# A change to a kernel

A Trainium2 kernel in raw Bass. Each change is traced through the code before it is run; then its result is given, and at the end why.

## The inputs

From the reference program:

~~~python
D_MODEL = 2048
BATCH = 1
SEQ = 256
DEPTH = 1
N_ATTN_HEADS = 8
HEAD_DIM = 128
D_ATTN = N_ATTN_HEADS * HEAD_DIM
D_CONV = D_MODEL - D_ATTN
D_MIX = D_ATTN + D_CONV
D_IN = 3 * D_ATTN + 2 * D_CONV
DILATED_BRANCHES = ((128, 1), (512, 4), (2048, 16))
BLK = 128
CONV_WIDTH = 31
D_FF = ((-(-8 * D_MODEL // 3) + 255) // 256) * 256
D_PLE = 256
EPS = 1e-6
kernel_name = "hymba_dilated_attn_conformer_conv_hybrid"
_drawn_inputs = setup_inputs
def setup_inputs(seed: int = 0) -> dict:
    key = jax.random.key(seed)
    ks = jax.random.split(key, 20)
    def nrm(k, shape, scale):
        return jax.random.normal(k, shape, jnp.float32) * scale
    def gain(k, n):
        return 1.0 + 0.02 * jax.random.normal(k, (DEPTH, n), jnp.float32)
    return {
        "x": nrm(ks[0], (BATCH, SEQ, D_MODEL), 1.0),
        "p": nrm(ks[1], (DEPTH, BATCH, SEQ, D_PLE), 1.0),
        "g_mix": gain(ks[2], D_MODEL),
        "w_in": nrm(ks[3], (DEPTH, D_MODEL, D_IN), D_MODEL ** -0.5),
        "w_dw": nrm(ks[4], (DEPTH, CONV_WIDTH, 1, D_CONV), CONV_WIDTH ** -0.5),
        "b_dw": nrm(ks[5], (DEPTH, D_CONV), 0.02),
        "g_conv_ln": gain(ks[6], D_CONV),
        "b_conv_ln": nrm(ks[7], (DEPTH, D_CONV), 0.02),
        "w_out": nrm(ks[8], (DEPTH, D_MIX, D_MODEL), D_MIX ** -0.5),
        "g_ffn": gain(ks[9], D_MODEL),
        "w_gate": nrm(ks[10], (DEPTH, D_MODEL, D_FF), D_MODEL ** -0.5),
        "w_up": nrm(ks[11], (DEPTH, D_MODEL, D_FF), D_MODEL ** -0.5),
        "w_down": nrm(ks[12], (DEPTH, D_FF, D_MODEL), D_FF ** -0.5),
        "g_ple": gain(ks[13], D_MODEL),
        "w_pgate": nrm(ks[14], (DEPTH, D_MODEL, D_MODEL), D_MODEL ** -0.5),
        "b_pgate": nrm(ks[15], (DEPTH, D_MODEL), 0.02),
        "w_ple": nrm(ks[16], (DEPTH, D_PLE, D_MODEL), D_PLE ** -0.5),
        "g_final": 1.0 + 0.02 * jax.random.normal(ks[17], (D_MODEL,), jnp.float32),
    }
def setup_inputs(seed=0):
    import zlib
    import numpy as np
    out = dict(_drawn_inputs(seed))
    spreads = {}
    factors = {'g_mix': 5.547,
     'b_dw': 10.19,
     'g_conv_ln': 18.975,
     'b_conv_ln': 19.963,
     'g_ffn': 4.358,
     'g_ple': 64.0,
     'b_pgate': 64.0,
     'g_final': 8.0}
    for name, (base, spread) in spreads.items():
        noise = np.random.default_rng([zlib.crc32(name.encode()), seed]).standard_normal(out[name].shape)
        drawn = base * np.exp(spread * noise) if base else spread * noise
        out[name] = __import__('jax').numpy.asarray(drawn.astype(out[name].dtype))
    for name, factor in factors.items():
        out[name] = (out[name] * factor).astype(out[name].dtype)
    return out
~~~

## The kernel

This version passes the check below. Parts that the changes do not touch are left out, as marked.

~~~python
import concourse.bass as bass
from concourse import mybir
from contextlib import ExitStack
F32 = mybir.dt.float32
F32R = mybir.dt.float32r
I32 = mybir.dt.int32
ALU = mybir.AluOpType
ACT = mybir.ActivationFunctionType
AX = mybir.AxisListType
P = 128
T = 256
TT = T // P
D = 2048
KC = D // P
NP = 512
HEADS, DH = 8, 128
D_ATTN = HEADS * DH
D_CONV = D - D_ATTN
CC = D_CONV // P
TAPS = 31
PAD = TAPS - 1
D_FF = 5632
FP = D_FF // NP
D_PLE = 256
EPS = 1e-6
SCALE = float(DH) ** -0.5
NEG = -1e30
IN0 = 0
IN_PANELS = ["cv0", "cg0", "cv1", "cg1", "q0", "k0", "v0", "q1", "k1", "v1"]
IN_COLUMN = {"q": 0, "k": D_ATTN, "v": 2 * D_ATTN, "cv": 3 * D_ATTN, "cg": 3 * D_ATTN + D_CONV}
WO_A = IN0 + 8 * len(IN_PANELS)
# ... lines 32 to 35 left out
LOOPS = FP - 1
PER_LOOP = 24
PLE0 = LOOP0 + PER_LOOP * LOOPS
# ... lines 39 to 41 left out
RAW = 4
SLOTS = 4
AHEAD = SLOTS
LAST = END - 8
POOL_UNTIL = WO_C
Q_WO_A, Q_WO_B, Q_WO_C = 10, 14, 18
Q_DOWN = 22
# ... lines 49 to 59 stand in the diff
def lo_count(m, it=0):
    if by_pool(m):
        return m // 4 + 1
# ... lines 63 to 68 left out
def hybrid_decoder_layer(nc, x, p, g_mix, w_in, w_dw, b_dw, g_conv_ln, b_conv_ln, w_out, g_ffn,
# ... lines 70 to 77 left out
    with ExitStack() as ctx:
        def sb(name, shape, dt=F32):
            return ctx.enter_context(nc.sbuf_tensor(name, shape, dt))
        def sem(name):
            return ctx.enter_context(nc.semaphore(name))
# ... lines 83 to 92 left out
        ident = sb("ident", [P, P])
        mean_w = sb("mean_w", [P, P])
        par = sb("par", [P, N_PAR])
        taps = sb("taps", [P, CC, 32])
        rb = sb("rb", [P, T])
        count = sb("count", [P, 384])
# ... lines 99 to 107 stand in the diff
        rden = sb("rden", [P, HEADS, TT])
        arena = sb("arena", [P, 11504])
        def part(at, *shape):
# ... lines 111 to 115 left out
        qT, kT = part(0, 4, T), part(1024, 4, T)
        v_sb = part(2048, TT, D_ATTN)
        u = part(4096, CC, PAD + T)
        conv = part(6384, CC, T)
        masked = part(8432, 2, 384)
# ... lines 121 to 126 stand in the diff
        branches = part(9584, 384)
        p_raw = part(6384, TT, D_PLE)
        taps_raw = part(6896, D_CONV)
        par_raw = part(7920, P)
        swish = part(0, TT, NP)
        act = part(1024, TT, NP)
        gate_p = part(0, TT, NP)
        pw = part(2048, TT, D)
        b_rows = part(6144, D)
        gf_rows = part(8192, D)
# ... lines 137 to 143 stand in the diff
        spare_lo = oT_lo[:, :, :].rearrange("p (s k a) t -> p s k (a t)", k=2, a=2)
        def slot_of(m):
            if LAST <= m < LAST + 4:
                return spare_hi[:, m - LAST], spare_lo[:, m - LAST]
            return w_hi[:, m % SLOTS], w_lo[:, m % SLOTS]
        def slot_free(engine, m, it=0):
# ... lines 150 to 157 left out
        par_loaded, small_loaded, rows_loaded = sem("par_loaded"), sem("small_loaded"), sem("rows_loaded")
        out_stored = [sem(f"out_stored{i}") for i in range(2 * TT)]
        hi_ready, lo_ready, lo_ready_pool = sem("hi_ready"), sem("lo_ready"), sem("lo_ready_pool")
        half_done = sem("half_done")
        panel_read = sem("panel_read")
        consts_ready, ident_ready, pad_ready, dist_ready = sem("consts_ready"), sem("ident_ready"), sem("pad_ready"), sem("dist_ready")
        par_turned, par_ready = sem("par_turned"), sem("par_ready")
        small_turned, taps_ready, pleT_hi_ready, pleT_ready = sem("small_turned"), sem("taps_ready"), sem("pleT_hi_ready"), sem("pleT_ready")
# ... lines 166 to 180 stand in the diff
        block = ctx.enter_context(nc.Block())
        @block.sync
        def _(sp):
            def load(n, src, it=0, dst=None):
                if n >= RAW:
                    last = 2 * (n - RAW) + 1
                    if by_pool(last):
                        sp.wait_ge(lo_ready, lo_count(last - 1))
                        sp.wait_ge(lo_ready_pool, lo_count(last))
# ... lines 190 to 195 stand in the diff
                for k in range(4):
                    if n < 4:
                        cols = slice(n * NP, (n + 1) * NP)
                        sp.dma_start(h[:, :, cols], x_rows[:, :, cols]).then_inc(x_loaded[n], 16)
                    load(n, w_in_v[:, 4 * k:4 * k + 4, column:column + NP])
# ... lines 201 to 239 left out
        def _(pool):
# ... lines 241 to 249 left out
            def root(norm, order, tiles=slice(0, TT)):
                if order == 0:
                    pool.wait_ge(consts_ready, 2)
                pool.wait_ge(msq_ready, order + 1)
                nc.gpsimd.tensor_tensor(rstd[:, norm, tiles], msq[:, norm, tiles], power[:, tiles], ALU.pow).then_inc(rstd_ready, 1)
            def split_lo(m):
                pool.wait_ge(hi_ready, m + 1)
                slot_free(pool, m)
                rows = slice(2 * (m % 2), 2 * (m % 2) + 2)
                nc.gpsimd.tensor_tensor(w_lo[:, m % SLOTS], w_raw[:, (m // 2) % RAW, rows],
                                        w_hi[:, m % SLOTS].bitcast(F32), ALU.subtract).then_inc(lo_ready_pool, 1)
# ... lines 261 to 271 stand in the diff
                for t in range(TT):
# ... lines 273 to 279 stand in the diff
                sc.wait_ge(raw_ready[(m // 2) % RAW], 16 * (m // 2 // RAW + 1) + 48 * it)
                slot_free(sc, m, it)
                rows = slice(2 * (m % 2), 2 * (m % 2) + 2)
                nc.scalar.activation(slot_of(m)[0], w_raw[:, (m // 2) % RAW, rows], ACT.Copy).then_inc(hi_ready, 1)
# ... lines 284 to 291 left out
            def gain_hi(norm, g_at, c, banks):
                sc.wait_ge(hT_done, 4 * norm + c + 1)
                for k in range(4):
                    ins = nc.scalar.activation(nT_hi[:, 4 * c + k], banks[k // 2][:, (k % 2) * T:(k % 2 + 1) * T],
                                               ACT.Identity, scale=par[:, g_at + 4 * c + k:g_at + 4 * c + k + 1])
                ins.then_inc(nT_hi_ready, 1)
            def exps(hd):
                sc.wait_ge(ntop_ready, hd + 1)
                if hd >= 2:
# ... lines 301 to 321 stand in the diff
                if m == 6:
# ... lines 323 to 341 stand in the diff
                    for i in range(4):
# ... lines 343 to 355 stand in the diff
                                             ACT.Copy).then_inc(convT_hi_ready, 1)
                for c in range(4):
                    if m == WO_C + 4 * (c + 1) + 1:
                        sc.wait_ge(panel_read, Q_WO_C + c + 1)
# ... lines 360 to 372 left out
            def sigmoid_gate(c, tiles=range(TT)):
                for t in tiles:
                    sc.wait_ge(gate_in, 2 * c + t + 1)
                    nc.scalar.activation(gate_p[:, t], gate_p[:, t], ACT.Sigmoid).then_inc(gate_p_ready, 1)
# ... lines 377 to 383 stand in the diff
                for t in range(PER_LOOP):
                    if t == 2:
                        act_hi(it)
                    if t == 8:
                        sc.wait_ge(act_ready, it + 1)
# ... lines 389 to 395 stand in the diff
                    for c in range(m - PLE0 - 2, m - PLE0):
                        for t in range(TT):
                            ins = nc.scalar.activation(pw[:, t, c * NP:(c + 1) * NP], PLE_BANKS[c][t][:, :], ACT.Copy)
                        ins.then_inc(pw_ready, 1)
                for c in range(4):
                    if m == DOWN0 + 3 + 2 * c:
                        sc.wait_ge(panel_read, Q_DOWN_LAST + c + 1)
# ... lines 403 to 405 left out
                for c in range(3):
                    if m == PG0 + 8 * (c + 1):
                        sigmoid_gate(c)
                    if m == PG0 + 8 * (c + 1) + 3:
                        sc.wait_ge(h_ready, c + 1)
                        sum_squares(3, c)
                for i in splits_at(m):
                    split_hi(i)
            for t in range(TT):
# ... lines 415 to 421 stand in the diff
        @block.vector
        def _(ve):
            def split_lo(m, it=0):
                ve.wait_ge(hi_ready, m + 1 + PER_LOOP * it)
                slot_free(ve, m, it)
                rows = slice(2 * (m % 2), 2 * (m % 2) + 2)
                hi, lo = slot_of(m)
                nc.vector.tensor_tensor(lo, w_raw[:, (m // 2) % RAW, rows], hi.bitcast(F32), ALU.subtract).then_inc(lo_ready, 1)
            def gain_lo(norm, g_at, c, banks):
                ve.wait_ge(nT_hi_ready, 4 * norm + c + 1)
                for k in range(4):
                    ins = nc.vector.scalar_tensor_tensor(
                        nT_lo[:, 4 * c + k], banks[k // 2][:, (k % 2) * T:(k % 2 + 1) * T],
                        par[:, g_at + 4 * c + k:g_at + 4 * c + k + 1], nT_hi[:, 4 * c + k].bitcast(F32),
                        ALU.mult, ALU.subtract)
                ins.then_inc(nT_ready, 1)
            def mean_square(norm, order):
                ve.wait_ge(sq_ready, 8 * (norm + 1))
                nc.vector.reduce_sum(msq[:, norm], sq[:, norm], axis=AX.X).then_inc(sum_ready, 1)
                ve.wait_ge(sum_ready, norm + 1)
                nc.vector.tensor_scalar(msq[:, norm], msq[:, norm], 1.0 / D, EPS, ALU.mult, ALU.add).then_inc(msq_ready, 1)
            def along_tokens(n):
                return rb[:, :].unsqueeze(1).broadcast_to([P, n, T])
            def add_panel(q, c, done, it=0):
                ve.wait_ge(half_done, done + PER_LOOP * it)
                for t in range(TT):
                    cols = slice(c * NP, (c + 1) * NP)
                    ins = nc.vector.tensor_tensor(h[:, t, cols], pair_of(q)[t][:, :], h[:, t, cols], ALU.add)
                ins.then_inc(panel_read, 1)
            def conv_ops(m):
                for g, (first, end) in enumerate(CONV_STEPS):
# ... lines 453 to 470 stand in the diff
                    ve.wait_ge(dist_ready, 2)
                    nc.vector.tensor_scalar(dist4, dist, 3, None, ALU.bitwise_and).then_inc(mask_step, 1)
# ... lines 473 to 479 left out
                if m == 7:
                    ve.wait_ge(mask_step, 5)
                    nc.vector.scalar_tensor_tensor(count[:, :], dist, 0.0, branches, ALU.is_ge, ALU.mult).then_inc(mask_step, 1)
                    ve.wait_ge(mask_step, 6)
                    nc.vector.tensor_scalar(mask[:, :], count[:, :], 0.0, NEG, ALU.is_equal, ALU.mult).then_inc(mask_step, 1)
            def row_max(hd):
# ... lines 486 to 491 stand in the diff
                    ins = nc.vector.tensor_tensor_reduce(
                        out=masked[:, hd % 2, lo:hi], in0=ps[4 + hd % 2][:, lo:hi], in1=mask[:, lo:hi],
# ... lines 494 to 500 stand in the diff
                    ins = nc.vector.tensor_tensor_reduce(
                        out=prob[:, hd % 2, lo:hi], in0=prob[:, hd % 2, lo:hi], in1=count[:, lo:hi],
                        scale=1.0, scalar=0.0, op0=ALU.mult, op1=ALU.add, accum_out=den[:, hd, t:t + 1])
# ... lines 504 to 547 stand in the diff
                                            pleT_hi[:, :, :].bitcast(F32), ALU.subtract).then_inc(pleT_ready, 1)
                if m == 7:
                    mean_square(0, 0)
# ... lines 551 to 560 stand in the diff
                        ve.wait_ge(gate_c_ready, g + 1)
# ... lines 562 to 576 stand in the diff
                        if m == start + halves * (c + 1):
                            if q > Q_WO_A:
                                ve.wait_ge(panel_read, q + c - 3)
                            add_panel(q + c, c, m)
                for c in range(4):
# ... lines 582 to 606 stand in the diff
                                                oT_hi[:, HEADS + 4 * i:HEADS + 4 * i + 4].bitcast(F32), ALU.subtract).then_inc(convT_ready, 1)
            def swiglu(j, done):
                ve.wait_ge(half_done, done)
# ... lines 610 to 624 left out
            with ve.Fori(0, LOOPS) as it:
# ... lines 626 to 636 left out
                ve.wait_ge(panel_read, Q_DOWN + 4 * it)
                add_panel(Q_DOWN + 3, 3, LOOP0 + PER_LOOP, it)
            def gate_input(c, tiles=range(TT)):
                if c:
# ... lines 641 to 647 stand in the diff
            def gated_input(c, tiles=range(TT)):
                cols = slice(c * NP, (c + 1) * NP)
                for t in tiles:
                    ve.wait_ge(gate_p_ready, 2 * c + t + 1)
                    nc.vector.tensor_tensor(gate_p[:, t], gate_p[:, t], pw[:, t, cols], ALU.mult).then_inc(gated, 1)
                for t in tiles:
                    ve.wait_ge(gated, 2 * c + t + 1)
# ... lines 655 to 661 stand in the diff
                        ve.wait_ge(panel_read, Q_DOWN_LAST + c - 3)
                        add_panel(Q_DOWN_LAST + c, c, m)
# ... lines 664 to 670 stand in the diff
                        gate_input(c)
                    if m == PG0 + 8 * (c + 1) + 1:
# ... lines 673 to 675 left out
            for t in range(TT):
# ... lines 677 to 680 left out
                nc.vector.reduce_sum(msq[:, 3, t:t + 1], sq[:, 3, t], axis=AX.X).then_inc(sum_ready, 1)
                ve.wait_ge(sum_ready, 3 + t + 1)
# ... lines 683 to 689 stand in the diff
        @block.tensor
        def _(pe):
            def arrived(m, it=0):
                pe.wait_ge(lo_ready_pool if by_pool(m) else lo_ready, lo_count(m, it))
            def tokens_by_columns(m, banks, x_hi, x_lo, first, last, it=0):
                arrived(m, it)
                s = m % SLOTS
                for k in range(2):
                    for t in range(TT):
                        rows = slice(t * P, (t + 1) * P)
# ... lines 700 to 704 left out
            def columns_by_tokens(m, banks, x_hi, x_lo, first, last):
                arrived(m)
                s = m % SLOTS
                for k in range(2):
                    for c in range(4):
                        dst = banks[c // 2][:, (c % 2) * T:(c % 2 + 1) * T]
# ... lines 711 to 739 left out
            def values(hd):
# ... lines 741 to 748 left out
                nc.tensor.matmul(ps[7][:, P:T], v_sb[:, 1, cols], probT[:, b, 2 * P:3 * P], start=False, stop=True).then_inc(o_done, 1)
            def spread(norm, bank, at):
                for t in range(TT):
                    ins = nc.tensor.matmul(bank[:, at + t * P:at + (t + 1) * P], rstd[:, norm, t:t + 1].broadcast_to([P, P]),
# ... lines 753 to 769 stand in the diff
                            ins = nc.tensor.transpose(ps[3][:, at:at + P], p_raw[:, t, k * P:(k + 1) * P], ident[:, :])
                    ins.then_inc(small_turned, 1)
                if m < 8 and m % 2 == 0:
                    pe.wait_ge(nT_ready, m // 2 + 1)
                if m == 9:
                    pe.wait_ge(rstd_ready, 1)
# ... lines 776 to 781 left out
                for hd in range(HEADS):
                    if m == SCORES_AT[hd]:
                        scores(hd)
                    if m == TURN_AT[hd]:
                        turn_probs(hd)
                    if m == VALUES_AT[hd]:
                        values(hd)
# ... lines 789 to 809 stand in the diff
                    pe.wait_ge(convT_ready, 2)
                if m == WO_B:
                    pe.wait_ge(oT_ready, HEADS)
                for c in range(4):
                    if m == WO_C + 4 * (c + 1) + 2:
                        pe.wait_ge(panel_read, Q_WO_C + c + 1)
# ... lines 816 to 819 left out
            def turn_last(c):
# ... lines 821 to 823 left out
                else:
                    pe.wait_ge(pw_ready, 4)
                turn_h(2, c, LOW[0])
            def turn_act(j):
                pe.wait_ge(act_ready, j + 1)
# ... lines 829 to 836 stand in the diff
                if k == 0 and q >= 2:
                    pe.wait_ge(panel_read, q - 1)
                product = tokens_by_columns if IN_PANELS[q][0] == "v" else columns_by_tokens
                rows = slice(2 * k, 2 * k + 2)
                product(m, pair_of(q), nT_hi[:, rows], nT_lo[:, rows], k == 0, k == 7)
            for q0, start, halves, k0 in ((Q_WO_A, WO_A, 2, 0), (Q_WO_B, WO_B, 2, 4), (Q_WO_C, WO_C, 4, HEADS)):
                for c in range(4):
                    for k in range(halves):
# ... lines 845 to 848 left out
                        rows = slice(k0 + 2 * k, k0 + 2 * k + 2)
                        tokens_by_columns(m, pair_of(q0 + c), oT_hi[:, rows], oT_lo[:, rows], k == 0, k == halves - 1)
            for m in range(FFN0, LOOP0):
# ... lines 852 to 855 left out
                rows = slice(2 * k, 2 * k + 2)
                tokens_by_columns(m, LOW[(m - FFN0) // 8], nT_hi[:, rows], nT_lo[:, rows], k == 0, k == 7)
            with pe.Fori(0, LOOPS) as it:
                pe.wait_ge(swish_ready, it + 1)
                for k in range(8):
                    if k == 2:
                        turn_act(it)
                    rows = slice(2 * k, 2 * k + 2)
                    tokens_by_columns(LOOP0 + k, LOW[0], nT_hi[:, rows], nT_lo[:, rows], k == 0, k == 7, it)
                pe.wait_ge(act_ready, it + 1)
                for k in range(8):
                    rows = slice(2 * k, 2 * k + 2)
                    tokens_by_columns(LOOP0 + 8 + k, LOW[1], nT_hi[:, rows], nT_lo[:, rows], k == 0, k == 7, it)
                pe.wait_ge(actT_ready, it + 1)
                for c in range(4):
                    pe.wait_ge(panel_read, Q_DOWN + c - 1 + 4 * it)
                    for k in range(2):
                        rows = slice(2 * k, 2 * k + 2)
                        tokens_by_columns(LOOP0 + 16 + 2 * c + k, pair_of(Q_DOWN + c), oT_hi[:, rows], oT_lo[:, rows], k == 0, k == 1, it)
# ... lines 875 to 883 stand in the diff
                    for f in range(2):
                        if c == 1 and k == 0 and f == 1:
                            pe.wait_ge(pw_ready, 1)
                        for t in range(TT):
                            rows = slice(t * P, (t + 1) * P)
                            dst = PLE_BANKS[2 * c + f][t][:, :]
                            nc.tensor.matmul(dst, pleT_hi[:, k, rows], w_hi[:, m % SLOTS, f], start=k == 0, stop=False)
                            nc.tensor.matmul(dst, pleT_hi[:, k, rows], w_lo[:, m % SLOTS, f], start=False, stop=False)
                            ins = nc.tensor.matmul(dst, pleT_lo[:, k, rows], w_hi[:, m % SLOTS, f], start=False, stop=k == 1)
                    ins.then_inc(half_done, 1)
            pe.wait_ge(actT_ready, FP)
            for c in range(4):
                pe.wait_ge(panel_read, Q_DOWN_LAST + c - 1)
                if c == 1:
                    pe.wait_ge(pw_ready, 2)
                for k in range(2):
                    if k == 0 and c >= 2:
                        turn_last(c - 2)
                    rows = slice(2 * k, 2 * k + 2)
                    tokens_by_columns(DOWN0 + 2 * c + k, pair_of(Q_DOWN_LAST + c), oT_hi[:, rows], oT_lo[:, rows], k == 0, k == 1)
            for c in range(3):
                if c < 2:
                    pe.wait_ge(panel_read, Q_PG + c - 1)
                else:
                    pe.wait_ge(gate_in, 2 * (c - 1))
                for k in range(8):
# ... lines 910 to 913 left out
                    rows = slice(2 * k, 2 * k + 2)
                    tokens_by_columns(PG0 + 8 * c + k, pair_of(Q_PG + c), nT_hi[:, rows], nT_lo[:, rows], k == 0, k == 7)
            pe.wait_ge(gate_in, 4)
            for t in range(TT):
                for m in range(LAST, END):
                    if t == 0:
                        arrived(m)
                    hi, lo = slot_of(m)
# ... lines 922 to 944 left out
~~~

## The check

Each version is built for the chip and then run in the instruction-level simulator with its race detector on. The run must end, and the outputs must be finite and agree with the reference within bounds. A version can fail by a data race, a semaphore race, a deadlock, NaN or inf, wrong values, a read of memory that it has not written, or a refusal by the build. The simulator fills memory that was never written with NaN and refuses most reads of bytes that still belong to an earlier tile.

## Change 1, to the kernel above

~~~diff
--- before.py
+++ after.py
@@ -49,11 +49,11 @@
 Q_DOWN_LAST = Q_DOWN + 4 * LOOPS
 Q_PG = Q_DOWN_LAST + 4
 SCORES_AT = {h: (49 + 2 * h if h < 4 else 73 + 2 * (h - 4)) for h in range(HEADS)}
-TURN_AT = {h: SCORES_AT[h] + 3 for h in range(HEADS)}
-VALUES_AT = {h: (58 + 2 * h if h < 4 else 82 + h - 4) for h in range(HEADS)}
-CONV_STEPS = [(17, 51), (51, 85)]
-CONV_OPS = 4 * TAPS
-MEAN_AT, VAR_AT, SPREAD_AT = 86, 89, 91
+TURN_AT = {h: SCORES_AT[h] + 4 for h in range(HEADS)}
+VALUES_AT = {h: (60 + 3 * h if h < 4 else 80 + 2 * (h - 4) if h < 7 else 85) for h in range(HEADS)}
+CONV_STEPS = [(18, 51), (51, 84)]
+CONV_OPS = 4 * (TAPS - 1)
+MEAN_AT, VAR_AT, SCALE_AT = 85, 88, 90
 G_MIX, G_FFN, G_PLE, B_DW, G_LN, B_LN, N_PAR = 0, 16, 32, 48, 56, 64, 72
 def by_pool(m):
     return m < POOL_UNTIL and m % 4 == 3
@@ -99,9 +99,11 @@
         mask = sb("mask", [P, 384])
         junk = sb("junk", [P, NP])
         sq = sb("sq", [P, 4, TT, 4])
-        msq = sb("msq", [P, 5, TT])
-        rstd = sb("rstd", [P, 5, TT])
-        power = sb("power", [P, TT])
+        msq = sb("msq", [P, 4, TT])
+        rstd = sb("rstd", [P, 4, TT])
+        power = sb("power", [P, T])
+        warm = sb("warm", [P, TT])
+        q_scale = sb("q_scale", [P, TT])
         top = sb("top", [P, HEADS, TT])
         ntop = sb("ntop", [P, HEADS, TT])
         den = sb("den", [P, HEADS, TT])
@@ -121,6 +123,7 @@
         prob = part(9200, 2, 384)
         probT = part(9968, 4, 384)
         gate_c = part(9968, 4, T)
+        pair_sum = sb("pair_sum", [P, 2, T])
         dist = part(8432, 384).bitcast(I32)
         dist4 = part(8816, 384).bitcast(I32)
         dist16 = part(9200, 384).bitcast(I32)
@@ -137,7 +140,7 @@
         ps = [ctx.enter_context(nc.psum_tensor(f"ps{i}", [P, NP], F32)) for i in range(8)]
         LOW = [(ps[0], ps[1]), (ps[2], ps[3])]
         HIGH = [(ps[4], ps[5]), (ps[6], ps[7])]
-        PLE_BANKS = [LOW[0], HIGH[1], LOW[1], LOW[0]]
+        PLE_BANKS = [LOW[0], LOW[1], HIGH[1], LOW[0]]
         def pair_of(q):
             return LOW[q % 2] if q < Q_DOWN else HIGH[q % 2]
         spare_hi = oT_hi[:, :, :].rearrange("p (s k a) t -> p s k (a t)", k=2, a=2)
@@ -166,15 +169,16 @@
         mask_step = sem("mask_step")
         hT_done, nT_hi_ready, nT_ready = sem("hT_done"), sem("nT_hi_ready"), sem("nT_ready")
         sq_ready, sum_ready, msq_ready, rstd_ready = sem("sq_ready"), sem("sum_ready"), sem("msq_ready"), sem("rstd_ready")
-        rb_spread, rb_ready = sem("rb_spread"), sem("rb_ready")
+        rb_spread, rb_ready, q_scale_ready = sem("rb_spread"), sem("rb_ready"), sem("q_scale_ready")
         gate_c_ready, u_ready = sem("gate_c_ready"), sem("u_ready")
-        conv_step = sem("conv_step")
-        mean_ready, centered, dev_squared, var_ready = sem("mean_ready"), sem("centered"), sem("dev_squared"), sem("var_ready")
-        ln_spread, ln_scaled, ln_silu, convT_hi_ready, convT_ready = sem("ln_spread"), sem("ln_scaled"), sem("ln_silu"), sem("convT_hi_ready"), sem("convT_ready")
+        conv_step, tap0_ready, conv_added = sem("conv_step"), sem("tap0_ready"), sem("conv_added")
+        mean_ready, centered, dev_squared, dev_added, var_ready = sem("mean_ready"), sem("centered"), sem("dev_squared"), sem("dev_added"), sem("var_ready")
+        var_eps_ready, ln_rstd_ready, ln_scaled, ln_silu, convT_hi_ready, convT_ready = sem("var_eps_ready"), sem("ln_rstd_ready"), sem("ln_scaled"), sem("ln_silu"), sem("convT_hi_ready"), sem("convT_ready")
         scores_ready, masked_ready, ntop_ready, exp_ready = sem("scores_ready"), sem("masked_ready"), sem("ntop_ready"), sem("exp_ready")
         den_ready, rden_ready, prob_ready = sem("den_ready"), sem("rden_ready"), sem("prob_ready")
         probT_turned, probT_ready, o_done, oT_hi_ready, oT_ready = sem("probT_turned"), sem("probT_ready"), sem("o_done"), sem("oT_hi_ready"), sem("oT_ready")
         h_ready = sem("h_ready")
+        table_loaded = sem("table_loaded")
         swish_ready, act_ready, actT_turned, actT_hi_ready, actT_ready = sem("swish_ready"), sem("act_ready"), sem("actT_turned"), sem("actT_hi_ready"), sem("actT_ready")
         pw_ready, gate_in, gate_p_ready, gated = sem("pw_ready"), sem("gate_in"), sem("gate_p_ready"), sem("gated")
         hg_ready, y_left_ready, y_right_ready, last_done = sem("hg_ready"), sem("y_left_ready"), sem("y_right_ready"), sem("last_done")
@@ -190,6 +194,7 @@
                     else:
                         sp.wait_ge(lo_ready, lo_count(last, it))
                 sp.dma_start(w_raw[:, n % RAW] if dst is None else dst, src).then_inc(raw_ready[n % RAW], 16)
+            sp.dma_start(par_raw[0:KC, :], g_mix[0].rearrange("(r c) -> r c", c=P)).then_inc(par_loaded, 16)
             n = 0
             for panel in IN_PANELS:
                 column = IN_COLUMN[panel[:-1]] + NP * int(panel[-1])
@@ -261,11 +266,20 @@
             for m in range(3, POOL_UNTIL, 4):
                 if m == AHEAD + 7:
                     root(0, 0)
-                if m == AHEAD + SPREAD_AT:
-                    root(4, 1)
+                if m == AHEAD + 51:
+                    pool.wait_ge(conv_step, CONV_OPS)
+                    nc.gpsimd.tensor_tensor(pair_sum[:, :, :], conv[:, 0:2], conv[:, 2:4], ALU.add).then_inc(conv_added, 1)
+                if m == AHEAD + MEAN_AT + 2:
+                    for i in range(2):
+                        pool.wait_ge(dev_squared, 2 * i + 2)
+                        nc.gpsimd.tensor_tensor(u[:, 4 * i:4 * i + 2, 0:T], u[:, 4 * i:4 * i + 2, 0:T],
+                                                u[:, 4 * i + 2:4 * i + 4, 0:T], ALU.add).then_inc(dev_added, 1)
                 split_lo(m)
-            root(1, 2)
-            root(2, 3)
+                if m == AHEAD + MEAN_AT + 2:
+                    pool.wait_ge(var_eps_ready, 1)
+                    nc.gpsimd.tensor_tensor(rb[:, :], rb[:, :], power[:, :], ALU.pow).then_inc(ln_rstd_ready, 1)
+            root(1, 1)
+            root(2, 2)
             pool.wait_ge(rows_loaded, 32)
             for c in range(3):
                 pool.wait_ge(sq_ready, 8 * 3 + 2 * (c + 1))
@@ -273,7 +287,7 @@
                     cols = slice(c * NP, (c + 1) * NP)
                     nc.gpsimd.tensor_tensor(h[:, t, cols], h[:, t, cols], gf_rows[:, cols], ALU.mult).then_inc(hg_ready, 1)
             for t in range(TT):
-                root(3, 4 + t, slice(t, t + 1))
+                root(3, 3 + t, slice(t, t + 1))
         @block.scalar
         def _(sc):
             def split_hi(m, it=0):
@@ -301,21 +315,43 @@
                     sc.wait_ge(probT_turned, hd - 1)
                 for lo, hi, t in ((0, P, 0), (P, 384, 1)):
                     ins = nc.scalar.activation(prob[:, hd % 2, lo:hi], masked[:, hd % 2, lo:hi], ACT.Exp,
-                                               scale=SCALE, bias=ntop[:, hd, t:t + 1])
+                                               scale=q_scale[:, t:t + 1], bias=ntop[:, hd, t:t + 1])
                 ins.then_inc(exp_ready, 1)
-            for at, v, rows in ((G_MIX, g_mix, KC), (G_FFN, g_ffn, KC), (G_PLE, g_ple, KC),
-                                (B_DW, b_dw, CC), (G_LN, g_conv_ln, CC), (B_LN, b_conv_ln, CC)):
-                sc.dma_start(par_raw[at:at + rows, :], v[0].rearrange("(r c) -> r c", c=P)).then_inc(par_loaded, 16)
+            def divide(hd):
+                sc.wait_ge(rden_ready, hd + 1)
+                for lo, hi, t in ((0, P, 0), (P, 384, 1)):
+                    ins = nc.scalar.activation(prob[:, hd % 2, lo:hi], prob[:, hd % 2, lo:hi], ACT.Copy,
+                                               scale=rden[:, hd, t:t + 1])
+                ins.then_inc(prob_ready, 1)
+            sc.wait_ge(consts_ready, 2)
+            nc.scalar.activation(warm[:, :], power[:, 0:TT], ACT.Copy).then_inc(table_loaded, 1)
             sc.wait_ge(par_ready, 1)
             gain_hi(0, G_MIX, 0, HIGH[0])
             for m in range(AHEAD):
+                if m == 2:
+                    gain_hi(0, G_MIX, 1, HIGH[1])
                 split_hi(m)
                 if m == 0:
+                    for at, v, rows in ((G_FFN, g_ffn, KC), (G_PLE, g_ple, KC), (B_DW, b_dw, CC),
+                                        (G_LN, g_conv_ln, CC), (B_LN, b_conv_ln, CC)):
+                        sc.dma_start(par_raw[at:at + rows, :], v[0].rearrange("(r c) -> r c", c=P)).then_inc(small_loaded, 16)
                     sc.dma_start(taps_raw[0:TAPS, :], w_dw[0, :, 0, :]).then_inc(small_loaded, 16)
                     sc.dma_start(p_raw[:, :, :], p_rows).then_inc(small_loaded, 16)
+            def take_panel(q):
+                kind, g = IN_PANELS[q][0], int(IN_PANELS[q][-1])
+                sc.wait_ge(half_done, 8 * (q + 1))
+                if IN_PANELS[q] == "q1":
+                    sc.wait_ge(scores_ready, 4)
+                for b in range(2):
+                    bank = pair_of(q)[b]
+                    if kind == "v":
+                        ins = nc.scalar.activation(v_sb[:, b, g * NP:(g + 1) * NP], bank[:, :], ACT.Copy, scale=rstd[:, 0, b:b + 1])
+                    else:
+                        ins = nc.scalar.activation(qT[:, 2 * b:2 * b + 2], bank[:, :].rearrange("p (c t) -> p c t", c=2), ACT.Copy)
+                ins.then_inc(panel_read, 1)
             def step(m):
                 for c in range(4):
-                    if c and m == 2 * c - 1:
+                    if c >= 2 and m == 2 * c - 2:
                         gain_hi(0, G_MIX, c, HIGH[c % 2])
                     if m == 2 * c:
                         sum_squares(0, c)
@@ -323,19 +359,31 @@
                     sc.wait_ge(small_turned, 1)
                     nc.scalar.activation(pleT_hi[:, :, :], ps[3][:, :].rearrange("p (k t) -> p k t", k=2),
                                          ACT.Copy).then_inc(pleT_hi_ready, 1)
+                if 8 < m <= WO_A and m % 8 == 0 and IN_PANELS[m // 8 - 1][0] in "qv":
+                    take_panel(m // 8 - 1)
                 for g in range(2):
+                    if m == CONV_STEPS[g][0]:
+                        sc.wait_ge(u_ready, g + 1)
+                        sc.wait_ge(pad_ready, 1)
+                        sc.wait_ge(taps_ready, 1)
+                        for c in range(4 * g, 4 * g + 4):
+                            ins = nc.scalar.activation(conv[:, c], u[:, c, 0:T], ACT.Identity, scale=taps[:, c, 0:1],
+                                                       bias=par[:, B_DW + c:B_DW + c + 1])
+                        ins.then_inc(tap0_ready, 1)
                     if m == 16 * (g + 1):
                         sc.wait_ge(panel_read, 2 * g + 2)
                         nc.scalar.activation(gate_c[:, :, :], gate_c[:, :, :], ACT.Sigmoid).then_inc(gate_c_ready, 1)
                 for hd in range(HEADS):
-                    if m == SCORES_AT[hd]:
+                    if m == SCORES_AT[hd] + 1:
                         exps(hd)
-                    if m == TURN_AT[hd]:
+                    if m == SCORES_AT[hd] + 3:
+                        divide(hd)
+                    if m == TURN_AT[hd] + 1:
                         sc.wait_ge(probT_turned, hd + 1)
                         if hd >= 4:
                             sc.wait_ge(o_done, hd - 3)
                         nc.scalar.activation(probT[:, hd % 4], ps[6][:, 0:384], ACT.Copy).then_inc(probT_ready, 1)
-                    if m == VALUES_AT[hd]:
+                    if m == VALUES_AT[hd] + 1:
                         sc.wait_ge(o_done, hd + 1)
                         nc.scalar.activation(oT_hi[:, hd], ps[7][:, 0:T], ACT.Copy).then_inc(oT_hi_ready, 1)
                 if m == MEAN_AT + 1:
@@ -343,13 +391,13 @@
                         sc.wait_ge(centered, i + 1)
                         nc.scalar.activation(u[:, 2 * i:2 * i + 2, 0:T], conv[:, 2 * i:2 * i + 2],
                                              ACT.Square).then_inc(dev_squared, 1)
-                if m == SPREAD_AT + 1:
+                if m == SCALE_AT + 1:
                     for c in range(CC):
                         if c % 2 == 0:
                             sc.wait_ge(ln_scaled, c // 2 + 1)
                         nc.scalar.activation(conv[:, c], conv[:, c], ACT.Silu, scale=par[:, G_LN + c:G_LN + c + 1],
                                              bias=par[:, B_LN + c:B_LN + c + 1]).then_inc(ln_silu, 1)
-                if m == SPREAD_AT + 2:
+                if m == SCALE_AT + 2:
                     for i in range(2):
                         sc.wait_ge(ln_silu, 4 * i + 4)
                         nc.scalar.activation(oT_hi[:, HEADS + 4 * i:HEADS + 4 * i + 4], conv[:, 4 * i:4 * i + 4],
@@ -377,7 +425,7 @@
             for m in range(IN0, LOOP0):
                 step(m)
                 if m == FFN0 + 8:
-                    sc.wait_ge(rstd_ready, 3)
+                    sc.wait_ge(rstd_ready, 2)
                     swish_of(m)
                 split_hi(m + AHEAD)
             with sc.Fori(0, LOOPS) as it:
@@ -389,7 +437,7 @@
                         swish_of(LOOP0 + 8 + PER_LOOP * it)
                     split_hi(LOOP0 + t + AHEAD, it)
             for m in range(PLE0, END):
-                if m == PLE0 + 2:
+                if m == PLE0 + 1:
                     act_hi(LOOPS)
                 if m in (PLE0 + 2, PLE0 + 4):
                     sc.wait_ge(half_done, m)
@@ -415,7 +463,7 @@
                 sigmoid_gate(3, [t])
                 sc.wait_ge(h_ready, 3 + t + 1)
                 sum_squares(3, 3, [t])
-                sc.wait_ge(rstd_ready, 5 + t)
+                sc.wait_ge(rstd_ready, 4 + t)
                 sc.wait_ge(hg_ready, 6 + t + 1)
                 cols = slice(D // 2, D)
                 nc.scalar.activation(h[:, t, cols], h[:, t, cols], ACT.Identity, scale=rstd[:, 3, t:t + 1]).then_inc(y_right_ready, 1)
@@ -453,18 +501,13 @@
                     if first <= m < end:
                         n = end - first
                         for i in range(CONV_OPS * (m - first) // n, CONV_OPS * (m - first + 1) // n):
-                            tap, c = i // 4, 4 * g + i % 4
+                            tap, c = i // 4 + 1, 4 * g + i % 4
                             if i == 0:
-                                ve.wait_ge(u_ready, g + 1)
-                                ve.wait_ge(pad_ready, 1)
-                            src = u[:, c, tap:tap + T]
-                            if tap == 0:
-                                ins = nc.vector.tensor_scalar(conv[:, c], src, taps[:, c, 0:1],
-                                                              par[:, B_DW + c:B_DW + c + 1], ALU.mult, ALU.add)
-                            else:
+                                ve.wait_ge(tap0_ready, g + 1)
+                            if i >= 4:
                                 ve.wait_ge(conv_step, CONV_OPS * g + i - 3)
-                                ins = nc.vector.scalar_tensor_tensor(conv[:, c], src, taps[:, c, tap:tap + 1],
-                                                                     conv[:, c], ALU.mult, ALU.add)
+                            ins = nc.vector.scalar_tensor_tensor(conv[:, c], u[:, c, tap:tap + T], taps[:, c, tap:tap + 1],
+                                                                 conv[:, c], ALU.mult, ALU.add)
                             ins.then_inc(conv_step, 1)
             def mask_steps(m):
                 if m == 5:
@@ -486,6 +529,7 @@
                 ve.wait_ge(scores_ready, hd + 1)
                 if hd == 0:
                     ve.wait_ge(mask_step, 7)
+                    ve.wait_ge(q_scale_ready, 1)
                 if hd >= 2:
                     ve.wait_ge(exp_ready, hd - 1)
                 for lo, hi, t in ((0, P, 0), (P, 384, 1)):
@@ -494,7 +538,7 @@
                         scale=1.0, scalar=3 * NEG, op0=ALU.add, op1=ALU.max, accum_out=top[:, hd, t:t + 1])
                 ins.then_inc(masked_ready, 1)
                 ve.wait_ge(masked_ready, hd + 1)
-                nc.vector.tensor_scalar(ntop[:, hd], top[:, hd], -SCALE, None, ALU.mult).then_inc(ntop_ready, 1)
+                nc.vector.scalar_tensor_tensor(ntop[:, hd], top[:, hd], -1.0, q_scale[:, :], ALU.mult, ALU.mult).then_inc(ntop_ready, 1)
             def normalise(hd):
                 ve.wait_ge(exp_ready, hd + 1)
                 for lo, hi, t in ((0, P, 0), (P, 384, 1)):
@@ -504,44 +548,38 @@
                 ins.then_inc(den_ready, 1)
                 ve.wait_ge(den_ready, hd + 1)
                 nc.vector.reciprocal(rden[:, hd], den[:, hd]).then_inc(rden_ready, 1)
-                ve.wait_ge(rden_ready, hd + 1)
-                for lo, hi, t in ((0, P, 0), (P, 384, 1)):
-                    ins = nc.vector.tensor_scalar(prob[:, hd % 2, lo:hi], prob[:, hd % 2, lo:hi],
-                                                  rden[:, hd, t:t + 1], None, ALU.mult)
-                ins.then_inc(prob_ready, 1)
             def take_panel(q):
                 name = IN_PANELS[q]
                 kind, g = name[:-1], int(name[-1])
                 ve.wait_ge(half_done, 8 * (q + 1))
                 if q == 0:
                     ve.wait_ge(rb_ready, 1)
-                if name == "q1":
+                if name == "k1":
                     ve.wait_ge(scores_ready, 4)
                 if name == "cg1":
                     ve.wait_ge(u_ready, 1)
                 for b in range(2):
-                    bank = pair_of(q)[b]
-                    if kind == "v":
-                        ins = nc.vector.tensor_scalar(v_sb[:, b, g * NP:(g + 1) * NP], bank[:, :], rstd[:, 0, b:b + 1], None, ALU.mult)
-                    else:
-                        dst = {"q": qT[:, 2 * b:2 * b + 2], "k": kT[:, 2 * b:2 * b + 2], "cg": gate_c[:, 2 * b:2 * b + 2],
-                               "cv": u[:, 4 * g + 2 * b:4 * g + 2 * b + 2, PAD:PAD + T]}[kind]
-                        ins = nc.vector.tensor_tensor(dst, bank[:, :].rearrange("p (c t) -> p c t", c=2), along_tokens(2), ALU.mult)
+                    dst = {"k": kT[:, 2 * b:2 * b + 2], "cg": gate_c[:, 2 * b:2 * b + 2],
+                           "cv": u[:, 4 * g + 2 * b:4 * g + 2 * b + 2, PAD:PAD + T]}[kind]
+                    ins = nc.vector.tensor_tensor(dst, pair_of(q)[b][:, :].rearrange("p (c t) -> p c t", c=2), along_tokens(2), ALU.mult)
                 ins.then_inc(panel_read, 1)
             ve.wait_ge(par_turned, 1)
-            nc.vector.tensor_copy(par[:, :], ps[3][:, 0:N_PAR]).then_inc(par_ready, 1)
+            nc.vector.tensor_copy(par[:, 0:KC], ps[3][:, 0:KC]).then_inc(par_ready, 1)
             ve.wait_ge(par_ready, 1)
             gain_lo(0, G_MIX, 0, HIGH[0])
             for m in range(AHEAD):
+                if m == 2:
+                    gain_lo(0, G_MIX, 1, HIGH[1])
                 if not by_pool(m):
                     split_lo(m)
             def step(m):
-                for c in range(1, 4):
-                    if m == 2 * c - 1:
+                for c in range(2, 4):
+                    if m == 2 * c - 2:
                         gain_lo(0, G_MIX, c, HIGH[c % 2])
                 if m == 6:
                     ve.wait_ge(small_turned, 1)
-                    nc.vector.tensor_copy(taps[:, :, 0:TAPS], ps[2][:, 0:CC * 32].rearrange("p (c k) -> p c k", k=32)[:, :, 0:TAPS]).then_inc(taps_ready, 1)
+                    nc.vector.tensor_copy(taps[:, :, 0:TAPS], ps[2][:, 0:CC * 32].rearrange("p (c k) -> p c k", k=32)[:, :, 0:TAPS])
+                    nc.vector.tensor_copy(par[:, KC:N_PAR], ps[2][:, T + KC:T + N_PAR]).then_inc(taps_ready, 1)
                 if m == 7:
                     ve.wait_ge(pleT_hi_ready, 1)
                     nc.vector.tensor_tensor(pleT_lo[:, :, :], ps[3][:, :].rearrange("p (k t) -> p k t", k=2),
@@ -551,10 +589,11 @@
                 mask_steps(m)
                 if m == 9:
                     ve.wait_ge(rb_spread, 1)
+                    nc.vector.tensor_scalar(q_scale[:, :], rstd[:, 0], SCALE, None, ALU.mult).then_inc(q_scale_ready, 1)
                     nc.vector.tensor_copy(rb[:, :], ps[6][:, 0:T]).then_inc(rb_ready, 1)
                 if m == 10:
                     take_panel(0)
-                if 8 < m <= WO_A and m % 8 == 0:
+                if 8 < m <= WO_A and m % 8 == 0 and IN_PANELS[m // 8 - 1][0] in "ck":
                     take_panel(m // 8 - 1)
                 for g in range(2):
                     if m == 16 * (g + 1) + 1:
@@ -562,15 +601,15 @@
                         ve.wait_ge(panel_read, 2 * g + 2)
                         nc.vector.tensor_tensor(u[:, 4 * g:4 * g + 4, PAD:PAD + T], u[:, 4 * g:4 * g + 4, PAD:PAD + T],
                                                 gate_c[:, :, :], ALU.mult).then_inc(u_ready, 1)
-                conv_ops(m)
                 for hd in range(HEADS):
                     if m == SCORES_AT[hd]:
                         row_max(hd)
-                    if m == SCORES_AT[hd] + 1:
+                    if m == SCORES_AT[hd] + 2:
                         normalise(hd)
-                    if m == VALUES_AT[hd]:
+                    if m == VALUES_AT[hd] + 1:
                         ve.wait_ge(oT_hi_ready, hd + 1)
                         nc.vector.tensor_tensor(oT_lo[:, hd], ps[7][:, 0:T], oT_hi[:, hd].bitcast(F32), ALU.subtract).then_inc(oT_ready, 1)
+                conv_ops(m)
                 ln_steps(m)
                 for q, start, halves in ((Q_WO_A, WO_A, 2), (Q_WO_B, WO_B, 2), (Q_WO_C, WO_C, 4)):
                     for c in range(4):
@@ -582,25 +621,25 @@
                     if m == WO_C + 4 * (c + 1) + 2:
                         gain_lo(1, G_FFN, c, HIGH[0])
                 if m == FFN0 + 3:
-                    mean_square(1, 2)
+                    mean_square(1, 1)
             def ln_steps(m):
-                def wide(bank):
-                    return bank[:, 0:T].unsqueeze(1).broadcast_to([P, 2, T])
+                def wide(tokens):
+                    return tokens.unsqueeze(1).broadcast_to([P, 2, T])
                 if m == MEAN_AT:
                     ve.wait_ge(mean_ready, 1)
                     for i in range(4):
                         c = slice(2 * i, 2 * i + 2)
-                        nc.vector.tensor_tensor(conv[:, c], conv[:, c], wide(ps[4]), ALU.subtract).then_inc(centered, 1)
+                        nc.vector.tensor_tensor(conv[:, c], conv[:, c], wide(ps[4][:, 0:T]), ALU.subtract).then_inc(centered, 1)
                 if m == VAR_AT:
                     ve.wait_ge(var_ready, 1)
-                    nc.vector.tensor_scalar(msq[:, 4], ps[4][:, 0:TT], EPS, None, ALU.add).then_inc(msq_ready, 1)
-                if m == SPREAD_AT:
-                    ve.wait_ge(ln_spread, 1)
+                    nc.vector.tensor_scalar(rb[:, :], ps[4][:, 0:T], EPS, None, ALU.add).then_inc(var_eps_ready, 1)
+                if m == SCALE_AT:
+                    ve.wait_ge(ln_rstd_ready, 1)
                     ve.wait_ge(centered, 4)
                     for i in range(4):
                         c = slice(2 * i, 2 * i + 2)
-                        nc.vector.tensor_tensor(conv[:, c], conv[:, c], wide(ps[4]), ALU.mult).then_inc(ln_scaled, 1)
-                if m == SPREAD_AT + 2:
+                        nc.vector.tensor_tensor(conv[:, c], conv[:, c], wide(rb[:, :]), ALU.mult).then_inc(ln_scaled, 1)
+                if m == SCALE_AT + 3:
                     for i in range(2):
                         ve.wait_ge(convT_hi_ready, i + 1)
                         nc.vector.tensor_tensor(oT_lo[:, HEADS + 4 * i:HEADS + 4 * i + 4], conv[:, 4 * i:4 * i + 4],
@@ -641,7 +680,7 @@
                     ve.wait_ge(h_ready, c)
                 else:
                     ve.wait_ge(rows_loaded, 32)
-                    ve.wait_ge(rstd_ready, 4)
+                    ve.wait_ge(rstd_ready, 3)
                 for t in tiles:
                     nc.vector.scalar_tensor_tensor(gate_p[:, t], pair_of(Q_PG + c)[t][:, :], rstd[:, 2, t:t + 1],
                                                    b_rows[:, c * NP:(c + 1) * NP], ALU.mult, ALU.add).then_inc(gate_in, 1)
@@ -655,7 +694,7 @@
                     ins = nc.vector.tensor_tensor(h[:, t, cols], h[:, t, cols], gate_p[:, t], ALU.add)
                 ins.then_inc(h_ready, 1)
             for m in range(PLE0, END):
-                if m == PLE0 + 2:
+                if m == PLE0 + 1:
                     act_lo(LOOPS)
                 for c in range(4):
                     if m == DOWN0 + 2 * (c + 1):
@@ -664,7 +703,7 @@
                     if m == DOWN0 + 4 + 2 * c:
                         gain_lo(2, G_PLE, c, LOW[0])
                 if m == DOWN0 + 11:
-                    mean_square(2, 3)
+                    mean_square(2, 2)
                 for c in range(3):
                     if m == PG0 + 8 * (c + 1):
                         ve.wait_ge(half_done, m)
@@ -683,7 +722,7 @@
                 nc.vector.tensor_scalar(msq[:, 3, t:t + 1], msq[:, 3, t:t + 1], 1.0 / D, EPS, ALU.mult, ALU.add).then_inc(msq_ready, 1)
                 cols = slice(3 * NP, 4 * NP)
                 nc.vector.tensor_tensor(h[:, t, cols], h[:, t, cols], gf_rows[:, cols], ALU.mult).then_inc(hg_ready, 1)
-                ve.wait_ge(rstd_ready, 5 + t)
+                ve.wait_ge(rstd_ready, 4 + t)
                 ve.wait_ge(hg_ready, 6 + t + 1)
                 cols = slice(0, D // 2)
                 nc.vector.tensor_scalar(h[:, t, cols], h[:, t, cols], rstd[:, 3, t:t + 1], None, ALU.mult).then_inc(y_left_ready, 1)
@@ -753,17 +792,17 @@
                                            ident[:, :], start=True, stop=True)
                 return ins
             def before(m):
-                if m in (0, 1, 3, 5):
-                    c = (m + 1) // 2
+                for c in {0: (0, 1), 2: (2,), 4: (3,)}.get(m, ()):
                     pe.wait_ge(x_loaded[c], 16)
                     if c >= 2:
                         pe.wait_ge(nT_ready, c - 1)
                     turn_h(0, c, HIGH[c % 2])
                 if m == 6:
-                    pe.wait_ge(small_loaded, 32)
+                    pe.wait_ge(small_loaded, 16 * 7)
                     pe.wait_ge(par_ready, 1)
                     for c in range(CC):
                         nc.tensor.transpose(ps[2][:, c * 32:c * 32 + TAPS], taps_raw[0:TAPS, c * P:(c + 1) * P], ident[0:TAPS, 0:TAPS])
+                    nc.tensor.transpose(ps[2][:, T:T + N_PAR], par_raw[0:N_PAR, :], ident[0:N_PAR, 0:N_PAR])
                     for k in range(2):
                         for t in range(TT):
                             at = k * T + t * P
@@ -789,21 +828,17 @@
                 if m == MEAN_AT:
                     pe.wait_ge(consts_ready, 1)
                     pe.wait_ge(masked_ready, HEADS)
-                    for c in range(CC):
-                        if c % 4 == 0:
-                            pe.wait_ge(conv_step, 2 * CONV_OPS if c else CONV_OPS)
-                        ins = nc.tensor.matmul(ps[4][:, 0:T], mean_w[:, :], conv[:, c], start=c == 0, stop=c == CC - 1)
+                    pe.wait_ge(conv_added, 1)
+                    pe.wait_ge(conv_step, 2 * CONV_OPS)
+                    chunks = [pair_sum[:, 0], pair_sum[:, 1]] + [conv[:, c] for c in range(4, CC)]
+                    for i, chunk in enumerate(chunks):
+                        ins = nc.tensor.matmul(ps[4][:, 0:T], mean_w[:, :], chunk, start=i == 0, stop=i == len(chunks) - 1)
                     ins.then_inc(mean_ready, 1)
                 if m == VAR_AT:
-                    pe.wait_ge(dev_squared, 4)
-                    for t in range(TT):
-                        for c in range(CC):
-                            ins = nc.tensor.matmul(ps[4][:, t:t + 1], u[:, c, t * P:(t + 1) * P], mean_w[:, 0:1],
-                                                   start=c == 0, stop=c == CC - 1)
+                    pe.wait_ge(dev_added, 2)
+                    for c in (0, 1, 4, 5):
+                        ins = nc.tensor.matmul(ps[4][:, 0:T], mean_w[:, :], u[:, c, 0:T], start=c == 0, stop=c == 5)
                     ins.then_inc(var_ready, 1)
-                if m == SPREAD_AT:
-                    pe.wait_ge(rstd_ready, 2)
-                    spread(4, ps[4], 0).then_inc(ln_spread, 1)
                 if m == WO_A:
                     pe.wait_ge(oT_ready, 4)
                 if m == WO_C:
@@ -829,8 +864,8 @@
                 pe.wait_ge(panel_read, Q_DOWN - 1 + 4 * j)
                 turn(act, 0, HIGH[0]).then_inc(actT_turned, 1)
             pe.wait_ge(ident_ready, 2)
-            pe.wait_ge(par_loaded, 16 * 6)
-            nc.tensor.transpose(ps[3][:, 0:N_PAR], par_raw[0:N_PAR, :], ident[0:N_PAR, 0:N_PAR]).then_inc(par_turned, 1)
+            pe.wait_ge(par_loaded, 16)
+            nc.tensor.transpose(ps[3][:, 0:KC], par_raw[0:KC, :], ident[0:KC, 0:KC]).then_inc(par_turned, 1)
             for m in range(IN0, WO_A):
                 before(m)
                 q, k = m // 8, m % 8
@@ -875,9 +910,9 @@
             for c in range(2):
                 if c == 0:
                     pe.wait_ge(swish_ready, FP)
+                    turn_act(LOOPS)
+                else:
                     pe.wait_ge(panel_read, Q_DOWN_LAST)
-                else:
-                    turn_act(LOOPS)
                 for k in range(2):
                     m = PLE0 + 2 * c + k
                     arrived(m)
~~~

### Trace

1. The hunks in order.
- Timetable: TURN_AT, VALUES_AT, CONV_STEPS, CONV_OPS 124 to 120, SCALE_AT replaces SPREAD_AT.
- Buffers: msq and rstd shrink, power grows to [P, T]; warm, q_scale and pair_sum are new.
- PLE_BANKS goes from [LOW0, HIGH1, LOW1, LOW0] to [LOW0, LOW1, HIGH1, LOW0].
- Semaphores: q_scale_ready, tap0_ready, conv_added, dev_added, var_eps_ready, ln_rstd_ready and table_loaded are added.
- Sync: the g_mix load moves to sp.
- Pool: pair sum, square sums, pow on rb, renumbered roots.
- Scalar: divide, take_panel for q and v, tap 0, warm; act_hi one step earlier.
- Vector: q_scale, shorter conv, par copied in two parts, k/c panels only.
- Tensor: turn_h regrouped, second par transpose, new mean and variance sums, turn_act(LOOPS) moved to c == 0.

2. Do the root numbers agree? msq_ready now counts norms 0, 1, 2, then norm 3 for t=0 and t=1, so it reaches 5. The roots wait for 1, 2, 3, 4, 5. The readers wait rstd_ready 2 (swish), 3 (gate_input) and 4+t (output). All agree.

3. Does the split par load hold? `small_loaded` gets five par DMAs, taps and p_raw, 7 in all, and PE waits `16 * 7`. Rows 0:16 come under par_loaded 16. The second transpose lands in ps[2] columns 256..327, while taps use 0..255. `par[:, KC:N_PAR]` is copied before taps_ready rises, and scalar waits taps_ready before reading B_DW. Closed.

4. Start-up. PE m=0 turns c=0 (ps4,5) and c=1 (ps6,7), m=2 turns c=2 after nT_ready 1, m=4 turns c=3 after nT_ready 2. Scalar's gain_hi(1) comes before split 2, and gain_hi(2) at step 2 needs only PE's `before(2)`, whose inputs, splits 0 and 1, already exist. No cycle.

5. Conv. i runs 0..119, so tap = i//4+1 is 1..30. For i<4 the wait is tap0_ready; for i=4 it is conv_step 1, the op on the same chunk. Group 0 ends at step 50 with 120. Pool at m = 55 (55 % 4 = 3) waits 120 and adds chunks 0..3. Centering waits mean_ready, which follows conv_added. The p_raw/taps_raw bytes under conv are read before small_turned, which precedes taps_ready. Closed.

6. panel_read now has two incrementing engines. Can k0 (vector) count before q0 (scalar)? k0 waits half_done 48. PE at m=44 needs split_hi(44), which scalar issues after take_panel(4) at step 40, so q0 comes first. k0 before v0 follows from vector's split_lo(52). v1 (scalar, step 80) against add_panel(10) (vector, step 82): vector at step 81 waits `oT_hi_ready` 5, which scalar raises at its step 81, after v1. Ordered.

7. Attention. q is left raw, and the per-query factor enters as q_scale in both exp and ntop, so the exponent is q_scale*(s - top). That is the same value as before. For head 7: row_max 79, exps 80, normalise 81, divide 82, turn 83, probT 84, values 85, oT_hi and oT_lo 86, before WO_B = 88. The waits always point to an earlier step, or to earlier work of the same step. Lines 741-748 of values are left out, so its own waits are not judged.

8. Layer norm. Pool at m = 91 waits dev_squared 2 and 4, sums chunks 0..3 into 0,1 and 4..7 into 4,5; PE sums (0,1,4,5). rb gets variance + EPS on vector, pow on Pool, then is multiplied after ln_rstd_ready. The last k panel read of rb is at step 72 on vector. ps[4] is overwritten only after dev_added, which implies centered 4. Values agree.

9. Space. Visible growth is 2048 (pair_sum), 1016 (power), 16 and minus 16 bytes, about 3 KiB. The w, h, nT and oT declarations are left out, so no exact total can be formed.

10. PLE, c == 0. turn_act(LOOPS) waits act_ready FP and panel_read Q_DOWN - 1 + 40 = Q_DOWN_LAST - 1 = 61. Panel 60 sat in HIGH[0], so it is free; LOW[0] and LOW[1] were consumed by swish and act. PE writes index 0 to LOW[0] and index 1 to LOW[1]. For c == 1, panel_read 62 frees HIGH[1] of panel 61; index 2 goes to HIGH[1] = ps6,7, and index 3 to LOW[0] after pw_ready 1. Closed so far.

11. Who empties HIGH[1]? Scalar at m == PLE0 + 4 waits `half_done, m` and copies c = 2 (ps6, ps7), then c = 3, each ending in `pw_ready`. Reading of ps6,7 is complete only at pw_ready 3.

12. Who writes HIGH[1] next? In the DOWN section, c=0 is pair_of(62) = HIGH[0] and c=1 is pair_of(63) = HIGH[1]. Its guard is `if c == 1: pe.wait_ge(pw_ready, 2)`. With the old table HIGH[1] was index 1, and 2 was exact. With the new table index 1 is LOW[1], so 2 says only that LOW[0] and LOW[1] were copied. Both of those counts come from scalar's m == PLE0 + 2 iteration.

13. Does anything else order it? panel_read Q_DOWN_LAST + 0 = 62 was already met before PLE c=1. actT_ready FP comes from the turn before PLE0. With DOWN0 = PLE0 + 4, arrived(DOWN0 + 2) needs split_hi(PLE0 + 6), which scalar issues at the end of iteration PLE0 + 2, before the copy at PLE0 + 4. Vector's matching split comes from its own iteration PLE0 + 2. The split that does follow the copy is PLE0 + 8 = DOWN0 + 4, first needed by c=2. turn_last with its pw_ready 4 starts only at c >= 2. So no printed wait links scalar's reads of ps6,7 to PE's start=True write at DOWN0 + 2.

14. Could timing hide it? DOWN0 and DOWN0 + 1 give PE two halves of work while scalar makes its copies, so values may survive, but that is no semaphore order. The Trainium skill's PSUM page says a TensorE write and a ScalarE access of one bank and quadrant at once is a collision, to be semaphore-guarded by bank.

15. Weighing. Steps 2 to 8 and 10 close; the left-out lines carry some risk. The fault of steps 12 and 13 is unordered on every schedule: the PE write of ps6/ps7 for down panel c=1 against the scalar read of PLE panel 2. A race detector should report it, ahead of any wrong value. The forecast is a data race.

Verdict before the run: it fails with a data race (chance of passing: 6 in 100).

### Result

The version failed with a data race.

~~~text
PsumBankConflict: PSUM bank conflict (core 0): PE WRITE(ps6) and the earlier Activation READ(ps6) both use PSUM bank 6, partitions 0-31, and nothing orders them: the earlier instruction is Activation instruction #562 and engine PE is only synchronized with Activation instructions through #560.
Prior Instruction I-1269 : ACT Activation wait:S[half_done]>=372 out=[dt.float32@arena_set+3072:[[11504, 128], [1, 512]]] in=[dt.float32@ps6_set:[[512, 128], [1, 512]], 0, 1, 0] func=ActivationFunctionType.Copy 
Current Instruction I-6127 :  PE Matmult wait:S[lo_ready]>=351 out=[dt.float32@ps6_set:[[512, 128], [1, 512]]] in=[dt.float32r@w_hi_set+2048:[[4096, 128], [1, 512]], dt.float32r@oT_hi_set:[[4096, 128], [1, 128]]] start_tensor_calc=True stop_tensor_calc=False tile_size=(128, 128) tile_position=(0, 0) 
~~~

## Trying a fix

Steps 11 to 13 found this. The reader is scalar's PLE copy for c = 2 (`half_done` 372 = PLE0 + 4, arena + 3072); PE's `lo_ready` 351 is 374 + 1 - 24, so m = DOWN0 + 2. `pw_ready` 2 stops before that copy of ps6; count 3 covers both banks.

~~~diff
--- before.py
+++ after.py
@@ -931,5 +931,5 @@
                 pe.wait_ge(panel_read, Q_DOWN_LAST + c - 1)
                 if c == 1:
-                    pe.wait_ge(pw_ready, 2)
+                    pe.wait_ge(pw_ready, 3)
                 for k in range(2):
                     if k == 0 and c >= 2:
~~~

Count 3 rises with scalar's second copy for c = 2, after both reads of HIGH[1], so PE's write is ordered. Those copies wait only for `half_done` 372, which PE raises before the DOWN section, so no cycle arises. The copy for c = 3 empties LOW[0], and its next writer likely has its own wait for 4. No space or other count changes. The remaining risk is a later fault in the renumbered `rstd_ready` waits, which recount correctly. Chance of passing: 90 in 100.

The patched version passed the check.

The run confirms that count 3 orders the write and brings no deadlock; the patched version was not run on a chip. The patch cures the fault and gives up only the overlap of down panel 1 with scalar's copy of panel 2. The forecast's "wait only for" names the batch's own wait; scalar's earlier splits and `act_hi` also come first. Its "likely" for LOW[0] rests on the left-out head of `turn_last`.

## Why change 1 failed

The deciding rule is that a write to a PSUM bank must be ordered after the last read of the panel now held there; a wait on the readers' semaphore does this by itself only if its count includes that read. It rests on the race report and on the Trainium skill's PSUM page, which says that colliding accesses raise an error and mostly return wrong read data. Before the change `HIGH[1]` held panel 1, so 2 was exact. A chip has the same unordered pair: a late scalar copy could collide or read down-projection sums as `pw`.

The trace in hindsight. Steps 11 to 13 decided it, and they hold: the old wait count stopped one panel short, and no other printed wait filled the gap.

The patched version differs from the failing one only in that wait, and its pass settles for this check the doubts left open: the space total of step 9 and the unseen waits inside `values` in step 7. Step 13 assumed which splits each iteration makes, since `splits_at` is left out, and step 6 assumed the place of vector's `split_lo(52)`, whose loop is left out; the scalar splits used in steps 4 and 6 are printed. The message's reach to #560 agrees with step 13.

To carry over. When a change permutes the table that assigns PSUM banks to panels, recompute every wait count that guards the next write to each bank: it must be at least the reader's count for the panel now held there, unless another wait already orders the write after that read.
